# A change to a kernel

A Trainium2 kernel in raw Bass for eight cores. Each change is traced through the code before it is run; then its result is given, and at the end why.

## The inputs

From the reference program:

~~~python
D_MODEL = 1024
BATCH = 4
SEQ = 4096
DEPTH = 1
DEC_BATCH = 16
DEC_SEQ = 16
PAST_LEN = 4096
CHUNK = 64
D_MIX = D_MODEL
D_POOL = D_MIX // 2
D_CONV = D_MIX - D_POOL
POOL_WINDOWS = (2, 4, 8, 16)
N_POOL_GROUPS = len(POOL_WINDOWS)
POOL_GROUP = D_POOL // N_POOL_GROUPS
POOL_HIST = max(POOL_WINDOWS) - 1
CONV_WIDTH = 31
CONV_HIST = CONV_WIDTH - 1
D_IN = 2 * D_POOL + 3 * D_CONV
RMS_EPS = 1e-6
LN_EPS = 1e-5
kernel_name = "hymba_pool_conformer_stream"
def setup_inputs(seed: int = 0) -> dict:
    key = jax.random.key(seed)
    ks = jax.random.split(key, 16)
    f32 = jnp.float32
    nrm = lambda k, s: jax.random.normal(k, s, f32)
    return {
        'x_prompt': nrm(ks[0], (BATCH, SEQ, D_MODEL)),
        'x_sample': nrm(ks[1], (DEC_BATCH, DEC_SEQ, D_MODEL)),
        'cache_pool': nrm(ks[2], (DEPTH, DEC_BATCH, POOL_HIST, D_POOL)),
        'cache_conv': 0.5 * nrm(ks[3], (DEPTH, DEC_BATCH, CONV_HIST, D_CONV)),
        'norm_g': 1.0 + 0.05 * nrm(ks[4], (DEPTH, D_MODEL)),
        'w_in': nrm(ks[5], (DEPTH, D_MODEL, D_IN)) * D_MODEL ** -0.5,
        'pool_mix': nrm(ks[6], (DEPTH, N_POOL_GROUPS, POOL_GROUP, POOL_GROUP)) * POOL_GROUP ** -0.5,
        'pool_scale': 1.0 + 0.1 * nrm(ks[7], (DEPTH, D_POOL)),
        'dw_w': nrm(ks[8], (DEPTH, CONV_WIDTH, D_CONV)) * CONV_WIDTH ** -0.5,
        'dw_b': 0.02 * nrm(ks[9], (DEPTH, D_CONV)),
        'ln_g': 1.0 + 0.05 * nrm(ks[10], (DEPTH, D_CONV)),
        'ln_b': 0.02 * nrm(ks[11], (DEPTH, D_CONV)),
        'pw_w': nrm(ks[12], (DEPTH, D_CONV, D_CONV)) * D_CONV ** -0.5,
        'pw_b': 0.02 * nrm(ks[13], (DEPTH, D_CONV)),
        'w_out': nrm(ks[14], (DEPTH, D_MIX, D_MODEL)) * D_MIX ** -0.5,
        'final_g': 1.0 + 0.05 * nrm(ks[15], (D_MODEL,)),
    }
~~~

## The kernel

This version passes the check below. Parts that the changes do not touch are left out, as marked.

~~~python
import functools
from contextlib import ExitStack
import numpy as np
import concourse.bass as bass
import concourse.mybir as mybir
from concourse.bass_utils import run_bass_kernel_spmd
F32 = mybir.dt.float32
BF16 = mybir.dt.bfloat16
ALU = mybir.AluOpType
AF = mybir.ActivationFunctionType
class Sched:
    def __init__(self, nc):
        self.nc = nc
        self.ops = []
        self.last_w = {}
        self.readers = {}
        self.last_dma = {}
        self.cur_batch = {}
        self.batch_last = {}
        self.over = []
    def op(self, eng, fn, reads=(), writes=(), dma=None, batch=None):
        idx = len(self.ops)
        deps = set()
        for k in reads:
            if k in self.last_w:
                deps.add(self.last_w[k])
        for k in writes:
            if k in self.last_w:
                deps.add(self.last_w[k])
            deps.update(self.readers.get(k, ()))
            if k not in self.last_w:
                for new, olds in self.over:
                    if k.startswith(new):
                        for old in olds:
                            if old in self.last_w:
                                deps.add(self.last_w[old])
                            deps.update(self.readers.get(old, ()))
        same_batch = (batch is not None and self.cur_batch.get(dma) == batch)
        if dma is not None and dma in self.last_dma and not same_batch:
            deps.add(self.last_dma[dma])
        deps.discard(idx)
        self.ops.append(dict(eng=eng, fn=fn, deps=deps, dma=dma, batch=batch))
        if batch is not None:
            self.cur_batch[dma] = batch
            self.batch_last[(dma, batch)] = idx
        if dma is not None:
            self.last_dma[dma] = idx
        for k in writes:
            self.last_w[k] = idx
            self.readers[k] = set()
        for k in reads:
            self.readers.setdefault(k, set()).add(idx)
        return idx
    def emit(self, stack):
# ... lines 55 to 98 left out
        for st in cnt:
            nm = ('d_' + st[1]) if isinstance(st, tuple) else ('e_' + st)
            sems[st] = stack.enter_context(nc.semaphore(nm))
# ... lines 102 to 120 left out
NPH = 16
NQ = 4
TAU = 128
VT = 130
UT = 129
WINS = (2, 4, 8, 16)
NTAP = 31
NG = 64
GCH = 8
NCHUNK = 8
EPS_RMS = 1e-6
EPS_LN = 1e-5
NPP = 145
NHG = 4
NXA = 8
def build_program():
    nc = bass.Bass("TRN2", target_bir_lowering=False)
    def din(name, shape):
        return nc.dram_tensor(name, list(shape), F32, kind="ExternalInput").ap()
    def dout(name, shape):
        return nc.dram_tensor(name, list(shape), F32, kind="ExternalOutput").ap()
# ... lines 142 to 146 left out
    wout_d = din("w_out", (128, 8, 1024))
    pww_d = din("pw_w", (128, 4, 512))
# ... lines 149 to 153 left out
    pp_d = din("pp", (128, NPP))
    id_d = din("ident", (128, 128))
# ... lines 156 to 161 left out
    vd_d = nc.dram_tensor("vdram", [NQ, 512, 4 * VT], BF16, kind="Internal").ap()
    base = (nc.sbuf_base + 63) // 64 * 64
    top = nc.sbuf_usable_end
    with ExitStack() as st:
        def at(off, name, shape, dt):
            n = 1
            for s_ in shape[1:]:
                n *= s_
            n *= 2 if dt == BF16 else 4
            off = (off + 31) // 32 * 32
            assert base + off + n <= top, (name, base + off + n, top)
            return nc.alloc_sbuf_tensor_at(name, list(shape), dt, offset=base + off), off + n
        o = 0
        HT, o = at(o, "HT", (128, NQ, 8, 512), BF16)
        z_win = o
        WIN, o = at(o, "WIN", (128, 20, 1024), BF16)
        WOUT, z = at(z_win, "WOUT", (128, 8, 1024), BF16)
        PWW, z = at(z, "PWW", (128, 4, 512), BF16)
# ... lines 180 to 183 left out
        STG = {}
# ... lines 185 to 190 left out
        MIXC = [None, None]
# ... lines 192 to 195 left out
        U, o = at(o, "U", (128, 4, NPH, UT), F32)
# ... lines 197 to 199 left out
        XA = []
# ... lines 201 to 203 left out
        HG = []
# ... lines 205 to 217 left out
        SGC = [None, None]
# ... lines 219 to 222 left out
        VST = [None, None]
        VST[0], o = at(o, "VST0", (128, 4, 4, VT), BF16)
        VST[1], o = at(o, "VST1", (128, 4, 4, VT), BF16)
        TH = [None, None]
        TH[0], o = at(o, "TH0", (128, 512), F32)
        TH[1], o = at(o, "TH1", (128, 512), F32)
        SGP = [None] * 4
# ... lines 230 to 237 left out
        LT = [None, None, None]
# ... lines 239 to 243 left out
        WT = [None, None, None]
        for k in range(3):
            WT[k], o = at(o, "WT%d" % k, (128, 24, 128), BF16)
        WTAB = [None, None]
# ... lines 248 to 253 left out
        XR = [None] * 4
# ... lines 255 to 258 left out
        o = max(o, z)
        GB, o = at(o, "GB", (128, 1024), F32)
        LNG, z = at(o - 4096, "LNG", (128, 512), F32)
        LNB, z = at(z, "LNB", (128, 512), F32)
        STA, o = at(o, "STA", (64, 512), F32)
        STB, o = at(o, "STB", (64, 512), F32)
        FGB, z = at(z_win + 24576, "FGB", (128, 1024), F32)
        ID32, o = at(o, "ID32", (128, 128), F32)
        IDB, o = at(o, "IDB", (128, 128), BF16)
        PP, o = at(o, "PP", (128, NPP), F32)
        o = (o + 31) // 32 * 32
        NEGH, o = at(o, "NEGH", (128, 4), F32)
# ... lines 271 to 274 left out
        o = (o + 31) // 32 * 32
        IOT, o = at(o, "IOT", (128, 16), F32)
        CNT, o = at(o, "CNT", (128, 16), F32)
        INV, o = at(o, "INV", (128, 4, 16), F32)
# ... lines 279 to 295 left out
        PSB_ = [st.enter_context(nc.psum_tensor("PS%d" % s, [128, 512], F32)) for s in range(8)]
        PSH = [p.bitcast(BF16)[:] for p in PSB_]
        S = Sched(nc)
        k_win = ['WIN%d' % m for m in range(12)]
        k_u = ['U%dq%d' % (c, q) for c in range(4) for q in range(4)] + ['U%dh' % c for c in range(4)]
        k_a = ['XA%d' % k for k in range(NXA)] + ['HG%d' % k for k in range(NHG)] + ['PSA', 'PSB', 'PRS'] + \
            ['THH%d' % c for c in range(4)] + ['SGPH%d' % c for c in range(4)]
# ... lines 303 to 305 left out
        k_v1 = ['VST1c%d' % c for c in range(4)] + ['VST1h']
        k_h0 = ['HT%d' % p for p in range(4)]
        for p in range(8, 16):
            S.over.append(('HT%d' % p, ['STG%d' % m for m in (8, 9, 10, 11)]))
        for m in (12, 16):
            S.over.append(('WIN%d' % m, ['STG%d' % i for i in (0, 4, 1, 5)]))
        for q in range(4):
            S.over.append(('VS%d' % q, ['STG%d' % i for i in (2, 6, 3, 7)]))
        for new, olds in (
                ('WOUT', k_win), ('PWW', k_win), ('DWB', k_win),
                ('MIXC', ['VS%d' % q for q in range(4)]), ('CO', k_u),
                ('PL', k_a), ('PA', k_a), ('PB', k_a), ('SGC', ['PA', 'PB']),
# ... lines 318 to 320 left out
                ('WT', ['XA%d' % k for k in range(4, NXA)]),
                ('LNG', ['GB']), ('LNB', ['GB']), ('FGB', ['WIN12']),
                ('JUNKB', k_h0),
                ('MIXCH', k_h0), ('THLNO', k_h0), ('T16', [])):
# ... lines 325 to 327 left out
        def psum():
            while cnt['ps'] % 8 in held:
                cnt['ps'] += 1
            i = cnt['ps'] % 8
            cnt['ps'] += 1
            return i, 'PS%d' % i
        def r3(ap, a):
            return ap.rearrange("p (a b) -> p a b", a=a)
        def load(dst, src, key, chan, eng='sp', extra=()):
            S.op(eng, lambda e: e.dma_start(out=dst, in_=src), writes=[key] + list(extra), dma=chan)
        def act(out, in_, func, reads, writes, **kw):
            S.op('act', lambda e: e.activation(out=out, in_=in_, func=func, **kw), reads=reads, writes=writes)
        def tt(out, a, b, op, reads, writes, eng='dve'):
            S.op(eng, lambda e: e.tensor_tensor(out=out, in0=a, in1=b, op=op), reads=reads, writes=writes)
        def ts(out, a, s1, op0, reads, writes, s2=None, op1=None, eng='dve'):
            if op1 is None:
                S.op(eng, lambda e: e.tensor_scalar(out=out, in0=a, scalar1=s1, scalar2=None, op0=op0),
                     reads=reads, writes=writes)
            else:
                S.op(eng, lambda e: e.tensor_scalar(out=out, in0=a, scalar1=s1, scalar2=s2, op0=op0, op1=op1),
                     reads=reads, writes=writes)
        def stt(out, a, s, b, op0, op1, reads, writes):
            S.op('dve', lambda e: e.scalar_tensor_tensor(out=out, in0=a, scalar=s, in1=b, op0=op0, op1=op1),
                 reads=reads, writes=writes)
        def mm(out, lhsT, rhs, start, stop, reads, writes):
            S.op('pe', lambda e: e.matmul(out, lhsT=lhsT, rhs=rhs, start=start, stop=stop),
                 reads=reads, writes=writes)
        def tr(out, in_, ident, reads, writes):
            S.op('pe', lambda e: e.transpose(out=out, in_=in_, identity=ident), reads=reads, writes=writes)
        MU, MVB, MVA, MGP, MGC = 8, 0, 4, 12, 16
        wkey = {}
        def load_win(lo, hi, chan):
            for m in range(lo, hi):
                wkey[m] = 'WIN%d' % lo
            S.op('pool', lambda e: e.dma_start(out=WIN[:, lo:hi, :],
                                               in_=win_d[:, lo:hi].rearrange("p m k c -> p m (k c)")),
                 writes=['WIN%d' % lo], dma=chan)
        def stage_win(m, eng):
            load(STG[m][:], win_d[:, m].rearrange("p k c -> p (k c)"), 'STG%d' % m, 'w%d' % m, eng)
        def cast_win(m, eng):
            wkey[m] = 'WIN%d' % m
            S.op(eng, lambda e: e.tensor_copy(out=WIN[:, m, :], in_=STG[m][:]), reads=['STG%d' % m],
                 writes=['WIN%d' % m])
        def wk(m, k):
            return WIN[:, m, k * 128:(k + 1) * 128]
        xt_d = xp_d.rearrange("(t p) d -> p t d", p=NPH)
        def load_x(p, eng='sp'):
            s = p % NXA
            load(XA[s][:], xt_d[p], 'XA%d' % s, 'xa%d' % s, eng)
        def gain():
            S.op('dve', lambda e: e.memset(ONE[:], 1.0), writes=['ONE'])
            for hf in range(2):
                b, bk = psum()
                mm(PSB_[b][:], ONE[:], XH[0:1, hf * 512:(hf + 1) * 512], True, True, ['ONE', 'GROW'], [bk])
                act(GB[:, hf * 512:(hf + 1) * 512], PSB_[b][:], AF.Copy, [bk], ['GB'])
        hg_of = {}
        def stat(i, kind):
            c = i * 4 + kind
            return STAT[:, c:c + 1], 'ST%d' % c
        def rms(i, xt, xk, a, npart, junk, junkk):
            ss, ssk = stat(i, a)
            rs, rsk = stat(i, a + 1)
            S.op('act', lambda e: e.activation(out=junk, in_=xt, func=AF.Square, scale=1.0 / 32.0,
                                               accum_out=ss[0:npart, :]),
                 reads=[xk, 'STAT'], writes=[ssk, junkk])
            ts(ss[0:npart, :], ss[0:npart, :], EPS_RMS, ALU.add, [ssk], [ssk])
            tt(rs[0:npart, :], ss[0:npart, :], NEGH[0:npart, 0:1], ALU.pow, [ssk, 'NEGH', 'STAT'], [rsk], eng='pool')
            return rs, rsk
        def pre(p):
            n = 64 if p == 'h' else 128
            i = 16 if p == 'h' else p
            xt = XH[0:64, :] if p == 'h' else XA[p % NXA][:]
            xk = 'XH' if p == 'h' else 'XA%d' % (p % NXA)
            h = cnt['hg'] % NHG
            cnt['hg'] += 1
            rs, rsk = rms(i, xt, xk, 0, n, HG[h][0:n, :], 'HG%d' % h)
            hg_of[p] = h
            stt(HG[h][0:n, :], xt, rs[0:n, :], GB[0:n, :], ALU.mult, ALU.mult, [xk, rsk, 'GB'], ['HG%d' % h])
        def trans(p):
            n = 64 if p == 'h' else 128
            h = hg_of[p]
            b, bk = psum()
            for k in range(8):
                tr(PSH[b][:, k * n:(k + 1) * n], HG[h][0:n, k * 128:(k + 1) * 128], IDB[0:n, 0:n],
                   ['HG%d' % h, 'IDB'], [bk])
            if p == 'h':
                act(HTH[:], r3(PSH[b][:, 0:512], 8), AF.Copy, [bk], ['HTH'])
            else:
                q, pq = p // 4, p % 4
                act(HT[:, q, :, pq * 128:(pq + 1) * 128], r3(PSH[b], 8), AF.Copy, [bk], ['HT%d' % p])
        def proj(q, m):
            b, bk = psum()
            if q == 'h':
                n = 64 if m < 12 else 32
                for k in range(8):
                    mm(PSB_[b][:, 0:n], wk(m, k), HTH[:, k, 0:n], k == 0, k == 7, [wkey[m], 'HTH'], [bk])
            else:
                hk = ['HT%d' % (4 * q + j) for j in range(4)]
                for k in range(8):
                    mm(PSB_[b][:], wk(m, k), HT[:, q, k, :], k == 0, k == 7, [wkey[m]] + hk, [bk])
            return PSB_[b], bk
        def u_unit(q, c):
            acc, bk = proj(q, MU + c)
            if q == 'h':
                act(US[:, c, :, 16:32], r3(acc[:, 0:32], 2), AF.Copy, [bk], ['USn%d' % c])
                act(U[:, c, :, 0:1], acc[:, 32:64].rearrange("p (a b) -> p a b", b=2)[:, :, 1:2], AF.Copy,
                    [bk], ['U%dh' % c])
            else:
                act(U[:, c, 4 * q:4 * q + 4, 1:UT], r3(acc[:], 4), AF.Copy, [bk], ['U%dq%d' % (c, q)])
        def u_first():
            bs = [psum() for _ in range(4)]
            held.update(b for b, _ in bs)
            def tile(j):
                for c in range(4):
                    for k in range(8):
                        mm(PSB_[bs[c][0]][:, j * 128:(j + 1) * 128], wk(MU + c, k),
                           HT[:, 0, k, j * 128:(j + 1) * 128], k == 0, k == 7, [wkey[MU + c], 'HT%d' % j], [bs[c][1]])
            def out():
                for c in range(4):
                    act(U[:, c, 0:4, 1:UT], r3(PSB_[bs[c][0]][:], 4), AF.Copy, [bs[c][1]], ['U%dq0' % c])
                    held.discard(bs[c][0])
            return tile, out
        def v_unit(q, c):
            acc, bk = proj(q, MVB + c)
            if q == 'h':
                act(THH[:, c, :], acc[:, 0:64], AF.Tanh, [bk], ['THH%d' % c], scale=0.5)
                acc2, bk2 = proj(q, MVA + c)
                stt(VS32[:, c, :, 32:48], r3(THH[:, c, 0:32], 2), 1.0, r3(acc2[:, 0:32], 2), ALU.add, ALU.mult,
                    [bk2, 'THH%d' % c], ['VSn%d' % c])
                stt(VH[:, c, :, :], THH[:, c, 32:64].rearrange("p (a b) -> p a b", b=2), 1.0,
                    acc2[:, 32:64].rearrange("p (a b) -> p a b", b=2), ALU.add, ALU.mult,
                    [bk2, 'THH%d' % c], ['VH%d' % c])
                return
            t = cnt['th'] % 2
            cnt['th'] += 1
            act(TH[t][:], acc[:], AF.Tanh, [bk], ['TH%d' % t], scale=0.5)
            acc2, bk2 = proj(q, MVA + c)
            s = q % 2
            th3, ac3 = r3(TH[t][:], 4), r3(acc2[:], 4)
            stt(VST[s][:, c, :, 2:VT], th3, 1.0, ac3, ALU.add, ALU.mult, [bk2, 'TH%d' % t], ['VST%dc%d' % (s, c)])
            v32 = V32T[:, c, :].rearrange("p (t a) -> p a t", t=2)[:, 4 * q:4 * q + 4, :]
            stt(v32, th3[:, :, 126:128], 1.0, ac3[:, :, 126:128], ALU.add, ALU.mult,
                [bk2, 'TH%d' % t], ['V32T%d_%d' % (q, c)])
        def v_halo(q):
            s = q % 2
            S.op('pool', lambda e: e.tensor_copy(out=VST[s][:, :, :, 0:2], in_=VH[:, :, 4 * q:4 * q + 4, :]),
                 reads=['VH%d' % c for c in range(4)], writes=['VST%dh' % s])
        def v_shuffle(q):
            s = q % 2
            S.op('sp', lambda e: e.dma_start(
                out=vd_d[q].rearrange("(c p) x -> p c x", p=128), in_=VST[s][:].rearrange("p c a x -> p c (a x)")),
                reads=['VST%dc%d' % (s, c) for c in range(4)] + ['VST%dh' % s], writes=['VD%d' % q], dma='vw%d' % s)
            S.op('sp', lambda e: e.dma_start(
                out=VS[32 * q:32 * q + 32, :, :],
                in_=vd_d[q].rearrange("(g j) (a x) -> (j a) g x", j=8, a=4)),
                reads=['VD%d' % q], writes=['VS%d' % q], dma='vr%d' % s)
        def add(out, a, b, rd, wr):
            tt(out, a, b, ALU.add, rd, wr)
        def pool_init():
            for t, k in ((PA, 'PA'), (PB, 'PB')):
                S.op('dve', lambda e, t=t: e.memset(t[:, :, 0:1], 0.0), writes=[k])
        def pool_group(c):
            uk = ['U%dq%d' % (c, q) for q in range(4)] + ['U%dh' % c]
            u3 = U[:, c]
            bufs = [(PA[:], 'PA'), (PB[:], 'PB')]
# ... lines 493 to 495 left out
            def level(dst, dk, src, sk, k):
                add(dst[:, k:16, :], src[:, k:16, :], src[:, 0:16 - k, :], sk, [dk])
                add(dst[:, 0:k, 1:UT], src[:, 0:k, 1:UT], src[:, 16 - k:16, 0:TAU], sk, [dk])
            def last(src, sk):
                stt(PL[:, c, :, :], src[:, :, 1:UT], 1.0 / WINS[c], u3[:, :, 1:UT], ALU.mult, ALU.subtract,
                    sk + uk, ['PL%d' % c])
                tt(T16[:], src[:, :, 1:2].rearrange("p a b -> p (a b)"), INV[:, c, :], ALU.mult,
                   sk + ['INV%d' % c], ['T16'])
                tt(PL[:, c, :, 0:1].rearrange("p a b -> p (a b)"), T16[:],
                   u3[:, :, 1:2].rearrange("p a b -> p (a b)"), ALU.subtract, ['T16'] + uk, ['PL%d' % c])
# ... lines 506 to 514 left out
        def pool_sample():
            for m, w in enumerate(WINS):
                uk = ['USn%d' % m, 'USh%d' % m]
                us = US[:, m]
                src, sk = us, uk
                bufs = [(PSA, 'PSA'), (PSB, 'PSB')]
                k = 1
                n = 0
                lo = 16 - (w - 1)
                while k < w:
                    dst, dk = bufs[n % 2]
                    n += 1
                    lo += k
                    add(dst[:, :, lo:32], src[:, :, lo:32], src[:, :, lo - k:32 - k], sk, [dk])
                    src, sk = dst, [dk]
                    k *= 2
                assert lo == 16
                stt(r3(PLS[:, m, :], 2), src[:, :, 16:32], 1.0 / w, us[:, :, 16:32], ALU.mult, ALU.subtract,
                    sk + uk, ['PLS%d' % m])
        def gp_unit(q, c):
            acc, bk = proj(q, MGP + c)
            b, pk = psum()
            if q == 'h':
                act(SGPH[:, c, :], acc[:, 0:32], AF.Silu, [bk], ['SGPH%d' % c])
                mm(PSB_[b][:, 0:32], PMW[:, c, :], PLS[:, c, :], True, True, ['PMW', 'PLS%d' % c], [pk])
                stt(MIXPH[:, c, :], PSB_[b][:, 0:32], PP[:, c:c + 1], SGPH[:, c, :], ALU.mult, ALU.mult,
                    [pk, 'PP', 'SGPH%d' % c], ['MIXPH%d' % c])
                return
            s = cnt['sgp'] % 4
            cnt['sgp'] += 1
            act(SGP[s][:], acc[:], AF.Silu, [bk], ['SGP%d' % s])
            plq = PL[:, c, 4 * q:4 * q + 4, :].rearrange("p a b -> p (a b)")
            mm(PSB_[b][:], PMW[:, c, :], plq, True, True, ['PMW', 'PL%d' % c], [pk])
            stt(plq, PSB_[b][:], PP[:, c:c + 1], SGP[s][:], ALU.mult, ALU.mult,
                [pk, 'PP', 'SGP%d' % s], ['MIXP%d_%d' % (q, c)])
        def load_wt(ch):
            S.op('pool', lambda e: e.dma_start(out=WTAB[ch % 2][:].rearrange("p a b -> p (a b)"), in_=wt_d[:, ch, :]),
                 writes=['WTAB%d' % (ch % 2)], dma='wtab%d' % (ch % 2))
        def build_wt(ch):
            s = ch % 3
            for j in range(8):
                act(WT[s][:, :, j * 16:(j + 1) * 16], WTAB[ch % 2][:], AF.Copy, ['PP', 'WTAB%d' % (ch % 2)],
                    ['WT%d_%d' % (s, j)], scale=PP[:, 13 + j:14 + j])
            if ch + 2 < NCHUNK:
                load_wt(ch + 2)
        vsk = ['VS%d' % q for q in range(4)]
        def conv_chunk(ch):
            s = ch % 3
            for hf in range(2):
                b, bk = psum()
                for gl in range(4):
                    g = ch * 8 + hf * 4 + gl
                    for bb in range(3):
                        mm(PSB_[b][:, gl * 128:(gl + 1) * 128], VS[:, g, 2 - bb:2 - bb + 128],
                           WT[s][:, (hf * 4 + gl) * 3 + bb, :], bb == 0, bb == 2,
                           vsk + ['WT%d_%d' % (s, j) for j in range(8)], [bk])
                c0 = (ch * 8 + hf * 4) * 8
                tt(CO[:, :, c0:c0 + 32], PSB_[b][:].rearrange("p (c t) -> p t c", t=16),
                   DWB[:, c0:c0 + 32].unsqueeze(1).to_broadcast([128, 16, 32]),
                   ALU.add, [bk, 'DWB'], ['CO%d_%d' % (ch, hf)])
        cok = ['CO%d_%d' % (ch, hf) for ch in range(8) for hf in range(2)]
        def conv_sample(cs):
            for c in cs:
                dw = PP[:, 21 + 31 * c:21 + 31 * c + 31]
                for s in range(2):
                    row = VS32[:, c, s, 2:33]
                    win = bass.AP(row.tensor, row.offset, [list(row.ap[0]), [1, 16], [1, NTAP]])
                    tt(PRODS[:, s], win, dw.unsqueeze(1).to_broadcast([128, 16, NTAP]), ALU.mult,
                       ['VSn%d' % c, 'VSh%d' % c, 'PP'], ['PRS'])
                S.op('dve', lambda e, c=c: e.tensor_reduce(
                    out=COS[:, c, :], in_=PRODS[:].rearrange("p s t k -> p (s t) k"),
                    axis=mybir.AxisListType.X, op=ALU.add),
                    reads=['PRS'], writes=['CS%d' % c])
                ts(COS[:, c, :], COS[:, c, :], 0.5, ALU.mult, ['CS%d' % c, 'PP'], ['CS%d' % c],
                   s2=PP[:, 4 + c:5 + c], op1=ALU.add)
        def ln_stats(q):
            for p in range(4 * q, 4 * q + 4):
                S.op('dve', lambda e, p=p: e.bn_stats(out=BNS[:, p, :], in_=CO[:, p, :]),
                     reads=cok, writes=['BNS%d' % p])
            for p in range(4 * q, 4 * q + 4):
                S.op('dve', lambda e, p=p: e.bn_aggr(out=MV[:, p, :], in_=BNS[:, p, :]),
                     reads=['BNS%d' % p], writes=['MV%d' % q])
            ln_rs(MV[:, 4 * q:4 * q + 4, 1:2].rearrange("p a b -> p (a b)"), RLN[:, 4 * q:4 * q + 4], 'MV%d' % q,
                  'RLN%d' % q, 128, 4)
        def ln_rs(var, rs, mk, rk, n, w):
            ts(rs, var, EPS_LN, ALU.add, [mk], [rk])
            tt(rs, rs, NEGH[0:n, 0:w], ALU.pow, [rk, 'NEGH'], [rk], eng='pool')
        def ln_apply_p(q, pq):
            p = 4 * q + pq
            ln_tile(CO[:, p, :], MV[:, p, 0:1], RLN[:, p:p + 1], 128, LNO[:, pq, :], 'LNO%d' % pq,
                    cok + ['MV%d' % q], 'RLN%d' % q)
        def ln_apply(q):
            for pq in range(4):
                ln_apply_p(q, pq)
        def ln_h():
            b, bk = psum()
            for c in range(4):
                tr(PSB_[b][0:32, c * 128:(c + 1) * 128], COS[:, c, :], ID32[:], ['CS%d' % c, 'ID32'], [bk])
            S.op('dve', lambda e: e.bn_stats(out=BNS[0:32, 16, :], in_=PSB_[b][0:32, :]), reads=[bk], writes=['BNS16'])
            S.op('dve', lambda e: e.bn_aggr(out=MV[0:32, 16, :], in_=BNS[0:32, 16, :]), reads=['BNS16'],
                 writes=['MVh'])
            ln_rs(MV[0:32, 16, 1:2], RLN[0:32, 16:17], 'MVh', 'RLNh', 32, 1)
            ln_tile(PSB_[b][0:32, :], MV[0:32, 16, 0:1], RLN[0:32, 16:17], 32, LNOH[:], 'LNOH', [bk, 'MVh'], 'RLNh')
        def lno_trans_h():
            b, bk = psum()
            for c in range(4):
                tr(PSH[b][:, c * 32:(c + 1) * 32], LNOH[:, c * 128:(c + 1) * 128], IDB[0:32, 0:32],
                   ['LNOH', 'IDB'], [bk])
            act(LNOTH[:].rearrange("p a b -> p (a b)"), PSH[b][:, 0:128], AF.Copy, [bk], ['THLNO'])
        def ln_tile(src, mean, rs, n, dst, dk, rd, rk):
            t = cnt['lt'] % 3
            cnt['lt'] += 1
            lt, lk = LT[t][0:n, :], 'LT%d' % t
            stt(lt, src, mean, LNG[0:n, :], ALU.subtract, ALU.mult, rd + ['LNG'], [lk])
            stt(lt, lt, rs, LNB[0:n, :], ALU.mult, ALU.add, [lk, rk, 'LNB'], [lk])
            act(dst, lt, AF.Silu, [lk], [dk])
        def lno_trans(q):
            for cc in range(2):
                b, bk = psum()
                for c in range(2):
                    for pq in range(4):
                        tr(PSH[b][:, c * 512 + pq * 128:c * 512 + pq * 128 + 128],
                           LNO[:, pq, (cc * 2 + c) * 128:(cc * 2 + c + 1) * 128], IDB[:],
                           ['LNO%d' % pq, 'IDB'], [bk])
                act(LNOT[:, cc * 2:cc * 2 + 2, :].rearrange("p a b -> p (a b)"), PSH[b], AF.Copy, [bk],
                    ['LNOT%d' % cc])
        def pw(q):
            s = q if q == 'h' else q % 2
            n = 32 if q == 'h' else 512
            src = LNOTH if q == 'h' else LNOT
            for m in range(4):
                b, bk = psum()
                for c in range(4):
                    mm(PSB_[b][:, 0:n], PWW[:, c, m * 128:(m + 1) * 128], src[:, c, 0:n], c == 0, c == 3,
                       ['PWW', 'THLNO' if q == 'h' else 'LNOT%d' % (c // 2)], [bk])
                dst = MIXCH[:, m, :] if q == 'h' else MIXC[s][:, m, :]
                sg = SGCH[:, m, :] if q == 'h' else SGC[s][:, m, :]
                stt(dst, PSB_[b][:, 0:n], PP[:, 8 + m:9 + m], sg, ALU.add, ALU.mult,
                    [bk, 'PP', ('SGCH_%d' % m if q == 'h' else 'SGC%s_%d' % (s, m))], [('MIXCH_%d' % m if q == 'h' else 'MIXC%s_%d' % (s, m))] )
        def gc_unit(q, m):
            acc, bk = proj(q, MGC + m)
            if q == 'h':
                act(SGCH[:, m, :], acc[:, 0:32], AF.Silu, [bk], ['SGCH_%d' % m])
            else:
                act(SGC[q % 2][:, m, :], acc[:], AF.Silu, [bk], ['SGC%d_%d' % (q % 2, m)])
        def load_xr(p):
            s = p % 4
            load(XR[s][:], xt_d[p], 'XR%d' % s, 'xr%d' % s, 'sp')
        def out_mm(p, nh):
            b, bk = psum()
            n = 32 if p == 'h' else 128
            for e_ in range(8):
                if p == 'h':
                    lh = MIXPH[:, e_, :] if e_ < 4 else MIXCH[:, e_ - 4, :]
                    lk = 'MIXPH%d' % e_ if e_ < 4 else 'MIXCH_%d' % (e_ - 4)
                else:
                    q, pq = p // 4, p % 4
                    if e_ < 4:
                        lh, lk = PL[:, e_, p, :], 'MIXP%d_%d' % (q, e_)
                    else:
                        lh, lk = MIXC[q % 2][:, e_ - 4, pq * 128:(pq + 1) * 128], 'MIXC%d_%d' % (q % 2, e_ - 4)
                mm(PSB_[b][0:n, :], lh, WOUT[:, e_, nh * 512:(nh + 1) * 512], e_ == 0, e_ == 7, [lk, 'WOUT'], [bk])
            xr, xk = (XH[0:32, :], 'XH') if p == 'h' else (XR[p % 4][:], 'XR%d' % (p % 4))
            tt(xr[:, nh * 512:(nh + 1) * 512], PSB_[b][0:n, :], xr[:, nh * 512:(nh + 1) * 512], ALU.add,
               [bk, xk], [xk])
        def fin(p):
            n = 32 if p == 'h' else 128
            i = 16 if p == 'h' else p
            xr, xk = (XH[0:32, :], 'XH') if p == 'h' else (XR[p % 4][:], 'XR%d' % (p % 4))
            return rms(i, xr, xk, 2, n, JUNKB[0:n, :], 'JUNKB')
        def fin2(p, rs, rsk):
            n = 32 if p == 'h' else 128
            xr, xk = (XH[0:32, :], 'XH') if p == 'h' else (XR[p % 4][:], 'XR%d' % (p % 4))
            stt(xr, xr, rs[0:n, :], FGB[0:n, :], ALU.mult, ALU.mult, [xk, rsk, 'FGB'], [xk])
            if p == 'h':
                S.op('sp', lambda e: e.dma_start(out=ys_d, in_=xr), reads=[xk], writes=['o_ys'], dma='st_s')
            else:
                S.op('sp', lambda e: e.dma_start(
                    out=yp_d.rearrange("(t p) d -> p t d", p=NPH)[p], in_=xr),
                    reads=[xk], writes=['o_yp%d' % p], dma='st%d' % (p % 4))
        def state_rows(src, nrows, scale, dst, stg, stgk, reads, okey, chan):
            b, bk = psum()
            for c in range(4):
                tr(PSB_[b][0:nrows, c * 128:(c + 1) * 128], src(c), ID32[:], reads(c) + ['ID32'], [bk])
            act(stg[0:nrows, :], PSB_[b][0:nrows, :], AF.Copy, [bk], [stgk], scale=scale)
            S.op('sp', lambda e: e.dma_start(out=dst, in_=stg[0:nrows, :]), reads=[stgk], writes=[okey], dma=chan)
        def state_out(kind):
            if kind == 'ss_pool':
                for s in range(2):
                    state_rows(lambda c, s=s: US[:, c, s, 17:32], 15, 1.0, ss_pool_d[s * 15:(s + 1) * 15, :],
                               (STA, STB)[s], ('STA', 'STB')[s], lambda c: ['USn%d' % c], 'o_ssp%d' % s,
                               ('st_a', 'st_b')[s])
            elif kind == 'ss_conv':
                for s in range(2):
                    state_rows(lambda c, s=s: VS32[:, c, s, 18:48], 30, 0.5, ss_conv_d[s * 30:(s + 1) * 30, :],
                               (STA, STB)[s], ('STA', 'STB')[s], lambda c: ['VSn%d' % c, 'VSh%d' % c],
                               'o_ssc%d' % s, ('st_a', 'st_b')[s])
            elif kind == 'sp_pool':
                state_rows(lambda c: U[:, c, 1:16, TAU:UT].rearrange("p a b -> p (a b)"), 15, 1.0, sp_pool_d,
                           STA, 'STA', lambda c: ['U%dq%d' % (c, q) for q in range(4)], 'o_spp', 'st_a')
            else:
                state_rows(lambda c: V32T[:, c, 2:32], 30, 0.5, sp_conv_d, STB, 'STB',
                           lambda c: ['V32T%d_%d' % (q, c) for q in range(4)], 'o_spc', 'st_b')
        def cache_prep():
            for m in range(4):
                b, bk = psum()
                tr(PSB_[b][:, 0:30], STA[0:30, m * 128:(m + 1) * 128], ID32[0:30, 0:30], ['STA', 'ID32'], [bk])
                act(US[:, m, :, 1:16], r3(PSB_[b][:, 0:30], 2), AF.Copy, [bk], ['USh%d' % m])
            for c in range(4):
                b, bk = psum()
                tr(PSB_[b][:, 0:60], STB[0:60, c * 128:(c + 1) * 128], ID32[0:60, 0:60], ['STB', 'ID32'], [bk])
                act(VS32[:, c, :, 2:32], r3(PSB_[b][:, 0:60], 2), AF.Copy, [bk],
                    ['VSh%d' % c], scale=2.0)
        JUNKB = at(0, "JUNKB", (128, 1024), BF16)[0]
        S.op('pool', lambda e: e.memset(NEGH[:], -0.5), writes=['NEGH'])
        S.op('pool', lambda e: e.memset(STAT[:], 0.0), writes=['STAT'])
        load(ID32[:], id_d, 'ID32', 'c_id')
        load(XH[0:1, :], ng_d, 'GROW', 'c_gb', 'act')
        load_x(0)
        stage_win(8, 'act')
        stage_win(9, 'sp')
        stage_win(10, 'act')
        load_x(1)
        stage_win(11, 'sp')
        load_x(2)
        load_x(3)
        stage_win(0, 'sp')
        stage_win(4, 'sp')
        load_x(4)
        load_x(5)
        stage_win(1, 'sp')
        stage_win(5, 'sp')
        load_x(6)
        load_x(7)
        stage_win(2, 'sp')
        stage_win(6, 'sp')
        S.op('sp', lambda e: e.dma_start(out=PP[:], in_=pp_d), writes=['PP'], dma='c_pp')
        S.op('dve', lambda e: e.tensor_copy(out=IDB[:], in_=ID32[:]), reads=['ID32'], writes=['IDB'])
        gain()
        load(XH[:], xh_d, 'XH', 'c_xh', 'sp', ['GROW'])
        stage_win(3, 'sp')
        stage_win(7, 'sp')
        load(STA[0:30, :], cpool_d, 'STA', 'c_sta')
        load(STB[0:60, :], cconv_d, 'STB', 'c_stb')
        S.op('pool', lambda e: e.iota(IOT[:], [[1, 16]], base=0, channel_multiplier=0,
                                      allow_small_or_imprecise_dtypes=True), writes=['IOT'])
        utile, uout = u_first()
        pre(0)
        pre(1)
        cast_win(8, 'dve')
        cast_win(9, 'dve')
        trans(0)
        pre(2)
        cast_win(10, 'dve')
        cast_win(11, 'dve')
        trans(1)
        utile(0)
        pre(3)
        cast_win(0, 'pool')
        cast_win(4, 'pool')
        trans(2)
        utile(1)
        for p in range(8, 12):
            load_x(p)
        pre(4)
        cast_win(1, 'pool')
        cast_win(5, 'pool')
        trans(3)
        utile(2)
        pre(5)
        utile(3)
        uout()
        trans(4)
        v_unit(0, 0)
        pre(6)
        cast_win(2, 'pool')
        cast_win(6, 'pool')
        trans(5)
        v_unit(0, 1)
        pre(7)
        cast_win(3, 'pool')
        cast_win(7, 'pool')
        for p in range(12, 16):
            load_x(p)
        trans(6)
        v_unit(0, 2)
        pre('h')
        trans(7)
        v_unit(0, 3)
        pre(8)
        trans('h')
        u_unit(1, 0)
        for c in range(4):
            u_unit('h', c)
        for c in range(4):
            v_unit('h', c)
        v_halo(0)
        v_shuffle(0)
        S.op('pool', lambda e: e.dma_start(out=PMW[:], in_=pmw_d), writes=['PMW'], dma='wpm')
        load_win(12, 16, 'wgp')
        load_win(16, 20, 'wgc')
        pre(9)
        trans(8)
        u_unit(1, 1)
        pre(10)
        trans(9)
        u_unit(1, 2)
        pre(11)
        trans(10)
        u_unit(1, 3)
        pre(12)
        trans(11)
        cache_prep()
        pre(13)
        u_unit(2, 0)
        trans(12)
        pre(14)
        u_unit(2, 1)
        trans(13)
        pre(15)
        u_unit(2, 2)
        trans(14)
        u_unit(2, 3)
        v_halo(1)
        v_unit(1, 0)
        trans(15)
        v_unit(1, 1)
        pool_sample()
        ts(CNT[:], IOT[:], PP[:, 12:13], ALU.add, ['IOT', 'PP'], ['CNT'], s2=1.0, op1=ALU.add)
        for m, w in enumerate(WINS):
            ts(INV[:, m, :], CNT[:], float(w), ALU.min, ['CNT'], ['INV%d' % m])
            S.op('dve', lambda e, m=m: e.reciprocal(out=INV[:, m, :], in_=INV[:, m, :]),
                 reads=['INV%d' % m], writes=['INV%d' % m])
        for c in (3, 2, 1, 0):
            u_unit(3, c)
            conv_sample((c,))
        state_out('ss_pool')
        for c in range(4):
            gp_unit('h', c)
        for c in range(4):
            gc_unit('h', c)
        load_wt(0)
        load_wt(1)
        pool_init()
        pg = iter([x for c in (3, 2, 1, 0) for x in pool_group(c)])
        def pooling(n):
            for _ in range(n):
                f = next(pg, None)
                if f is not None:
                    f()
        v_unit(1, 2)
        pooling(1)
        v_unit(1, 3)
        v_shuffle(1)
        pooling(1)
        load(LNG[:], rows_d[0:1, :].partition_broadcast(128), 'LNG', 'c_gb')
        load(LNB[:], rows_d[1:2, :].partition_broadcast(128), 'LNB', 'c_pp')
        state_out('ss_conv')
        v_halo(2)
        for c in range(4):
            v_unit(2, c)
            if c in (0, 2):
                build_wt(c // 2)
            pooling(1)
        v_shuffle(2)
        v_halo(3)
        for c in range(4):
            v_unit(3, c)
            if c == 0:
                build_wt(2)
            pooling(1)
        v_shuffle(3)
        S.op('pool', lambda e: e.dma_start(out=PWW[:], in_=pww_d), writes=['PWW'], dma='wpm')
        S.op('pool', lambda e: e.dma_start(out=WOUT[:], in_=wout_d), writes=['WOUT'], dma='wgp')
        load(DWB[:], rows_d[2:3, :].partition_broadcast(128), 'DWB', 'c_sta')
        for q in range(4):
            gp_unit(q, 3)
            pooling(1)
        state_out('sp_pool')
        for q in range(4):
            gp_unit(q, 2)
            pooling(1)
        pooling(20)
        ch = 0
        for c in (1, 0):
            for q in range(4):
                conv_chunk(ch)
                if ch + 3 < NCHUNK:
                    build_wt(ch + 3)
                ch += 1
                gp_unit(q, c)
        load(FGB[:], fg_d.partition_broadcast(128), 'FGB', 'c_stb')
        for p in range(4):
            load_xr(p)
        ln_stats(0)
        for m in range(4):
            gc_unit(0, m)
        ln_apply(0)
        ln_h()
        state_out('sp_conv')
        ln_stats(1)
        for m in range(4):
            gc_unit(1, m)
        lno_trans(0)
        pw(0)
        lno_trans_h()
        pw('h')
        ln_apply_p(1, 0)
        ln_apply_p(1, 1)
        pend = None
        def fin_pend():
            fin2(*pend)
            if pend[0] != 'h' and pend[0] + 4 < NPH:
                load_xr(pend[0] + 4)
        for q in range(4):
            for pq in range(4):
                p = 4 * q + pq
                out_mm(p, 0)
                if pend is not None:
                    fin_pend()
                out_mm(p, 1)
                pend = (p,) + fin(p)
                if q < 2:
                    gc_unit(q + 2, pq)
                if pq == 2 and q < 3:
                    lno_trans(q + 1)
                if q < 3 and pq < 2:
                    ln_apply_p(q + 1, pq + 2)
                if q < 2 and pq == 1:
                    ln_stats(q + 2)
                if q < 2 and pq >= 2:
                    ln_apply_p(q + 2, pq - 2)
            if q == 1:
                out_mm('h', 0)
                fin_pend()
                out_mm('h', 1)
                pend = ('h',) + fin('h')
            if q < 3:
                pw(q + 1)
        fin_pend()
        outs = ['o_ys', 'o_ssp0', 'o_ssp1', 'o_ssc0', 'o_ssc1', 'o_spp', 'o_spc']
        outs += ['o_yp%d' % p for p in range(NPH)]
        S.op('sp', None, reads=outs)
        info = S.emit(st)
        info['sbuf'] = base + o_end
        info['top'] = top
    return nc, info
_CACHE = {}
def _get_program():
    if 'nc' not in _CACHE:
        _CACHE['nc'], _CACHE['info'] = build_program()
    return _CACHE['nc']
def _pack_pp(inp, pos0):
    pp = np.zeros((128, NPP), np.float32)
    def col4(v):
        return np.ascontiguousarray(np.asarray(v, np.float32).reshape(4, 128).T)
    pp[:, 0:4] = col4(inp['pool_scale'][0])
    pp[:, 4:8] = col4(inp['dw_b'][0])
    pp[:, 8:12] = col4(inp['pw_b'][0])
    pp[:, 12] = pos0
    r = np.arange(128)
    pp[r, 13 + (r % 32) // 4] = 0.5
    dw = np.asarray(inp['dw_w'][0], np.float32)
# ... lines 978 to 1046 left out
~~~

## The check

Each version is built for the chip and then run in the instruction-level simulator with its race detector on. The run must end, and the outputs must be finite and agree with the reference within bounds. A version can fail by a data race, a semaphore race, a deadlock, NaN or inf, wrong values, a read of memory that it has not written, or a refusal by the build. The simulator fills memory that was never written with NaN and refuses most reads of bytes that still belong to an earlier tile. The race detector takes semaphore waits and drains, with what follows from them, as order. Queue order serves between TensorE's matmuls and transposes, except in the row-tile case below; on another engine it does not order a compute instruction's write after an earlier compute instruction's read, whatever the distance. It also counts as data races, when nothing orders them, two engines on one PSUM bank and 32-partition quadrant, reads included; two matmuls from different row tiles of one tiling mode into one bank and quadrant; and two Pool instructions in which different Q7 cores both read or both write the same 16 partitions, the cores being counted from each operand's start partition. A wait on an engine's compute instruction covers its earlier compute instructions. Most reads of SBUF or PSUM bytes last written under another tensor's name are refused, padding included.

## Change 1, to the kernel above

~~~diff
--- before.py
+++ after.py
@@ -379,7 +379,8 @@
             for hf in range(2):
                 b, bk = psum()
                 mm(PSB_[b][:], ONE[:], XH[0:1, hf * 512:(hf + 1) * 512], True, True, ['ONE', 'GROW'], [bk])
-                act(GB[:, hf * 512:(hf + 1) * 512], PSB_[b][:], AF.Copy, [bk], ['GB'])
+                S.op('dve', lambda e, b=b, hf=hf: e.tensor_copy(out=GB[:, hf * 512:(hf + 1) * 512], in_=PSB_[b][:]),
+                     reads=[bk], writes=['GB'])
         hg_of = {}
         def stat(i, kind):
             c = i * 4 + kind
@@ -434,17 +435,19 @@
                     [bk], ['U%dh' % c])
             else:
                 act(U[:, c, 4 * q:4 * q + 4, 1:UT], r3(acc[:], 4), AF.Copy, [bk], ['U%dq%d' % (c, q)])
-        def u_first():
+        def u_tiles(q):
             bs = [psum() for _ in range(4)]
             held.update(b for b, _ in bs)
-            def tile(j):
-                for c in range(4):
+            def tile(j, cs=(0, 1, 2, 3)):
+                for c in cs:
                     for k in range(8):
                         mm(PSB_[bs[c][0]][:, j * 128:(j + 1) * 128], wk(MU + c, k),
-                           HT[:, 0, k, j * 128:(j + 1) * 128], k == 0, k == 7, [wkey[MU + c], 'HT%d' % j], [bs[c][1]])
+                           HT[:, q, k, j * 128:(j + 1) * 128], k == 0, k == 7, [wkey[MU + c], 'HT%d' % (4 * q + j)],
+                           [bs[c][1]])
             def out():
                 for c in range(4):
-                    act(U[:, c, 0:4, 1:UT], r3(PSB_[bs[c][0]][:], 4), AF.Copy, [bs[c][1]], ['U%dq0' % c])
+                    act(U[:, c, 4 * q:4 * q + 4, 1:UT], r3(PSB_[bs[c][0]][:], 4), AF.Copy, [bs[c][1]],
+                        ['U%dq%d' % (c, q)])
                     held.discard(bs[c][0])
             return tile, out
         def v_unit(q, c):
@@ -728,117 +731,106 @@
         JUNKB = at(0, "JUNKB", (128, 1024), BF16)[0]
         S.op('pool', lambda e: e.memset(NEGH[:], -0.5), writes=['NEGH'])
         S.op('pool', lambda e: e.memset(STAT[:], 0.0), writes=['STAT'])
-        load(ID32[:], id_d, 'ID32', 'c_id')
+        S.op('pool', lambda e: e.iota(IOT[:], [[1, 16]], base=0, channel_multiplier=0,
+                                      allow_small_or_imprecise_dtypes=True), writes=['IOT'])
         load(XH[0:1, :], ng_d, 'GROW', 'c_gb', 'act')
+        load(ID32[:], id_d, 'ID32', 'c_id', 'act')
         load_x(0)
-        stage_win(8, 'act')
+        stage_win(8, 'sp')
         stage_win(9, 'sp')
-        stage_win(10, 'act')
         load_x(1)
+        stage_win(10, 'sp')
         stage_win(11, 'sp')
         load_x(2)
         load_x(3)
-        stage_win(0, 'sp')
-        stage_win(4, 'sp')
-        load_x(4)
-        load_x(5)
-        stage_win(1, 'sp')
-        stage_win(5, 'sp')
-        load_x(6)
-        load_x(7)
-        stage_win(2, 'sp')
-        stage_win(6, 'sp')
-        S.op('sp', lambda e: e.dma_start(out=PP[:], in_=pp_d), writes=['PP'], dma='c_pp')
+        for m in (0, 4, 1, 5, 2, 6, 3, 7):
+            stage_win(m, 'sp')
         S.op('dve', lambda e: e.tensor_copy(out=IDB[:], in_=ID32[:]), reads=['ID32'], writes=['IDB'])
         gain()
         load(XH[:], xh_d, 'XH', 'c_xh', 'sp', ['GROW'])
-        stage_win(3, 'sp')
-        stage_win(7, 'sp')
+        for p in range(4, 8):
+            load_x(p)
+        S.op('sp', lambda e: e.dma_start(out=PP[:], in_=pp_d), writes=['PP'], dma='c_pp')
         load(STA[0:30, :], cpool_d, 'STA', 'c_sta')
         load(STB[0:60, :], cconv_d, 'STB', 'c_stb')
-        S.op('pool', lambda e: e.iota(IOT[:], [[1, 16]], base=0, channel_multiplier=0,
-                                      allow_small_or_imprecise_dtypes=True), writes=['IOT'])
-        utile, uout = u_first()
+        utile, uout = u_tiles(0)
         pre(0)
-        pre(1)
         cast_win(8, 'dve')
         cast_win(9, 'dve')
+        pre(1)
         trans(0)
-        pre(2)
+        utile(0, (0, 1))
         cast_win(10, 'dve')
         cast_win(11, 'dve')
+        pre(2)
         trans(1)
-        utile(0)
+        utile(0, (2, 3))
         pre(3)
-        cast_win(0, 'pool')
-        cast_win(4, 'pool')
         trans(2)
         utile(1)
+        trans(3)
+        utile(2)
+        utile(3)
+        uout()
         for p in range(8, 12):
             load_x(p)
+        for m in (0, 4, 1, 5, 2, 6, 3, 7):
+            cast_win(m, 'pool')
+        for c in range(4):
+            v_unit(0, c)
+        pre('h')
         pre(4)
-        cast_win(1, 'pool')
-        cast_win(5, 'pool')
-        trans(3)
-        utile(2)
+        trans('h')
         pre(5)
-        utile(3)
-        uout()
-        trans(4)
-        v_unit(0, 0)
-        pre(6)
-        cast_win(2, 'pool')
-        cast_win(6, 'pool')
-        trans(5)
-        v_unit(0, 1)
-        pre(7)
-        cast_win(3, 'pool')
-        cast_win(7, 'pool')
-        for p in range(12, 16):
-            load_x(p)
-        trans(6)
-        v_unit(0, 2)
-        pre('h')
-        trans(7)
-        v_unit(0, 3)
-        pre(8)
-        trans('h')
-        u_unit(1, 0)
-        for c in range(4):
-            u_unit('h', c)
         for c in range(4):
             v_unit('h', c)
         v_halo(0)
         v_shuffle(0)
+        utile, uout = u_tiles(1)
+        trans(4)
+        pre(6)
+        trans(5)
+        utile(0)
+        pre(7)
+        trans(6)
+        utile(1)
+        for p in range(12, 16):
+            load_x(p)
+        pre(8)
+        trans(7)
+        utile(2)
+        pre(9)
+        utile(3)
+        uout()
         S.op('pool', lambda e: e.dma_start(out=PMW[:], in_=pmw_d), writes=['PMW'], dma='wpm')
         load_win(12, 16, 'wgp')
         load_win(16, 20, 'wgc')
-        pre(9)
         trans(8)
-        u_unit(1, 1)
+        for c in range(4):
+            u_unit('h', c)
         pre(10)
         trans(9)
-        u_unit(1, 2)
         pre(11)
         trans(10)
-        u_unit(1, 3)
+        cache_prep()
         pre(12)
         trans(11)
-        cache_prep()
+        u_unit(2, 0)
         pre(13)
-        u_unit(2, 0)
+        u_unit(2, 1)
         trans(12)
         pre(14)
-        u_unit(2, 1)
+        u_unit(2, 2)
         trans(13)
         pre(15)
-        u_unit(2, 2)
+        u_unit(2, 3)
         trans(14)
-        u_unit(2, 3)
         v_halo(1)
         v_unit(1, 0)
         trans(15)
+        conv_sample((0,))
         v_unit(1, 1)
+        conv_sample((1,))
         pool_sample()
         ts(CNT[:], IOT[:], PP[:, 12:13], ALU.add, ['IOT', 'PP'], ['CNT'], s2=1.0, op1=ALU.add)
         for m, w in enumerate(WINS):
@@ -847,12 +839,12 @@
                  reads=['INV%d' % m], writes=['INV%d' % m])
         for c in (3, 2, 1, 0):
             u_unit(3, c)
-            conv_sample((c,))
+            if c >= 2:
+                for i in (3 - c, 5 - c):
+                    gp_unit('h', i)
+                    gc_unit('h', i)
+        conv_sample((2, 3))
         state_out('ss_pool')
-        for c in range(4):
-            gp_unit('h', c)
-        for c in range(4):
-            gc_unit('h', c)
         load_wt(0)
         load_wt(1)
         pool_init()
@@ -884,8 +876,6 @@
                 build_wt(2)
             pooling(1)
         v_shuffle(3)
-        S.op('pool', lambda e: e.dma_start(out=PWW[:], in_=pww_d), writes=['PWW'], dma='wpm')
-        S.op('pool', lambda e: e.dma_start(out=WOUT[:], in_=wout_d), writes=['WOUT'], dma='wgp')
         load(DWB[:], rows_d[2:3, :].partition_broadcast(128), 'DWB', 'c_sta')
         for q in range(4):
             gp_unit(q, 3)
@@ -895,6 +885,8 @@
             gp_unit(q, 2)
             pooling(1)
         pooling(20)
+        S.op('pool', lambda e: e.dma_start(out=PWW[:], in_=pww_d), reads=['VS3'], writes=['PWW'], dma='wpm')
+        S.op('pool', lambda e: e.dma_start(out=WOUT[:], in_=wout_d), reads=['VS3'], writes=['WOUT'], dma='wgp')
         ch = 0
         for c in (1, 0):
             for q in range(4):
@@ -913,14 +905,16 @@
         ln_h()
         state_out('sp_conv')
         ln_stats(1)
-        for m in range(4):
+        for m in range(3):
             gc_unit(1, m)
         lno_trans(0)
+        gc_unit(1, 3)
         pw(0)
         lno_trans_h()
         pw('h')
         ln_apply_p(1, 0)
         ln_apply_p(1, 1)
+        ln_apply_p(1, 2)
         pend = None
         def fin_pend():
             fin2(*pend)
@@ -936,21 +930,23 @@
                 pend = (p,) + fin(p)
                 if q < 2:
                     gc_unit(q + 2, pq)
+                if pq == 1 and q < 3:
+                    lno_trans(q + 1)
                 if pq == 2 and q < 3:
-                    lno_trans(q + 1)
-                if q < 3 and pq < 2:
-                    ln_apply_p(q + 1, pq + 2)
+                    pw(q + 1)
+                if q < 3 and pq == 0:
+                    ln_apply_p(q + 1, 3)
                 if q < 2 and pq == 1:
                     ln_stats(q + 2)
                 if q < 2 and pq >= 2:
                     ln_apply_p(q + 2, pq - 2)
+                if q < 2 and pq == 3:
+                    ln_apply_p(q + 2, 2)
             if q == 1:
                 out_mm('h', 0)
                 fin_pend()
                 out_mm('h', 1)
                 pend = ('h',) + fin('h')
-            if q < 3:
-                pw(q + 1)
         fin_pend()
         outs = ['o_ys', 'o_ssp0', 'o_ssp1', 'o_ssc0', 'o_ssc1', 'o_spp', 'o_spc']
         outs += ['o_yp%d' % p for p in range(NPH)]
~~~

### Trace

1. Hunks in order.
- `gain`: the PSUM to `GB` evacuation moves from ACT to DVE, on banks 0 and 1.
- `u_first` becomes `u_tiles(q)`: four held banks, a column subset `cs`, and keys `HT%d' % (4 * q + j)` and `U%dq%d`.
- Prologue: iota first, ID32 on the ACT queue, all STG loads on SP, and `load_x(4..7)` after `gain`.
- Main sequence: all eight pool casts precede `v_unit(0, ·)`. `pre('h')`, `trans('h')` and the h units move, `u_tiles(1)` replaces `u_unit(1, c)`, and `cache_prep` moves earlier. This touches HG, XA, HT, HTH, VST0 and PSUM.
- `conv_sample` is split into 0, 1 and (2, 3). The h gates go inside the loop over c. This touches PRS, CS, SGPH, MIXPH and SGCH.
- PWW and WOUT loads move behind pooling and gain `reads=['VS3']`.
- Tail: `gc_unit(1, 3)` follows `lno_trans(0)`, and `ln_apply_p`, `lno_trans` and `pw` shift inside the output loop. This touches LNO, LNOT, SGC and MIXC.

2. `gain`. The lambda binds `b=b, hf=hf`, so late binding cannot swap banks. DVE may read fp32 PSUM and write fp32 SBUF. `reads=[bk], writes=['GB']` keeps the matmul to copy edge, and the reader `stt` in `pre` names `GB`. `XH` is then reloaded with the extra write `GROW`, which picks up the matmul readers of `GROW`. In `gain`, ACT no longer touches these banks. How `emit` turns a DVE to DVE edge into a wait is left out, but the edge is recorded.

3. `u_tiles(0)` banks. After `gain` the counter is 2, so `bs` is banks 2, 3, 4, 5, all held. `trans(0)` takes 6, `trans(1)` 7, `trans(2)` 0 (counter 8), `trans(3)` 1. No held bank is handed out. `out()` discards all four after recording its ACT copies. The next user of such a bank depends on that reader through its `PS` key.

4. Accumulation in a held bank. Does `utile(0, (2, 3))` or a later j destroy a partial sum? `start` clears the written bits of the whole bank in the written quadrants, not the data. Each 128-column group runs k = 0..7 before another group starts in that bank, so a finished group is only read afterwards. Trips: j=0 with c=0,1; j=0 with c=2,3; then j=1, 2, 3 with all c. All sixteen groups are written before `uout()`, so no column of the evacuated banks lacks a value.

5. `wkey` and weights. `utile(0, (0, 1))` needs `wkey[8]` and `wkey[9]`; `cast_win(8)` and `cast_win(9)` stand before it. `utile(0, (2, 3))` follows casts 10 and 11. `v_unit(0, c)` needs 0..7, and the loop `for m in (0, 4, 1, 5, 2, 6, 3, 7): cast_win(m, 'pool')` stands immediately before it. No KeyError and no read of an unwritten WIN row.

6. HT keys. `utile(1)` reads HT1 after `trans(1)`; `utile(2)` and `utile(3)` follow `trans(3)`. For q=1: `trans(4)`, `trans(5)`, then `utile(0)` reads HT4. `utile(1)` reads HT5, `utile(2)` reads HT6 and comes after `trans(7)`, and `utile(3)` reads HT7. The output slice `4 * q:4 * q + 4` is 4..7 with keys `U%dq1`, the same bytes and names as the removed `u_unit(1, c)`.

7. HG slots. The `pre` order is 0,1,2,3,h,4,5,6,7,8,9,10,11,12,13,14,15, giving slots 0,1,2,3,0,1,2,3,0,1,2,3,0,1,2,3,0. Is a slot refilled before its transpose is recorded?
- `pre('h')` reuses 0 after `trans(0)`; `pre(4)` after `trans(1)`; `pre(5)` after `trans(2)`; `pre(6)` after `trans(3)`.
- `pre(7)` follows `trans('h')`; `pre(8)` follows `trans(4)`; `pre(9)` follows `trans(5)`; `pre(10)` follows `trans(6)`; `pre(11)` follows `trans(7)`.
- `pre(12)` follows `trans(8)`; `pre(13)` follows `trans(9)`; `pre(14)` follows `trans(10)`; `pre(15)` follows `trans(11)`.

Every transpose reads its own data.

8. XA slots. `load_x(8..11)` refills slots 0..3 after `pre(0..3)`. `load_x(12..15)` refills 4..7 and comes after `pre(7)`. The loads of 4..7 precede `pre(4)`. The WAR edges go by the `XA` keys.

9. Overlaid STG buffers. `S.over` sees only accesses recorded before the first write of the new key, so every cast must be recorded earlier. `VS0` is first written in `v_shuffle(0)`, after all pool casts. `WIN12` and `WIN16` come later still. `HT8` is written by `trans(8)`, after casts 8..11. All closed by program order.

10. `u_tiles(1)` holds four banks only across `trans(4..7)` and the utile calls, which have four free banks to rotate through. Nothing there runs `proj`. `held` is empty again before `trans(8)`.

11. h path. `trans('h')` writes HTH before `v_unit('h', c)` and before the later `u_unit('h', c)`. `v_halo(0)` needs VH, written by `v_unit('h', c)`. `cache_prep` fills US columns 1..15 and VS32 columns 2..31 before `conv_sample((0,))` and `pool_sample`. US columns 16..31 come from `u_unit('h')`, earlier. PP is loaded in the prologue.

12. `conv_sample` and the h gates. Channels 0, 1, then (2, 3) cover all four; PRODS is guarded by `PRS`. The indices `(3 - c, 5 - c)` give 0,2 for c=3 and 1,3 for c=2. `gp_unit('h', i)` reads PLS, written in `pool_sample`, and PMW. PA, PB and PL overlay k_a, which holds PRS, THH and SGPH. Their first write is `pool_init` or later, behind every one of those uses. Could SGPH share bytes with PRS, now that their order changes? Those allocation lines are left out. Each has its own key in k_a and the printed entries give no overlay between them, so the printed text shows no conflict.

13. PWW and WOUT. WOUT covers WIN rows 0..7 and PWW rows 8..9; the last readers, `v_unit(3, c)` and `u_unit(3, c)`, are recorded before. The first readers are `pw(0)` and `out_mm(0, 0)`, afterwards. `VS3` was written by `v_shuffle(3)`, so the added dependency points backwards. Could the pool queue deadlock? Every edge made by `op` points to a smaller index and each queue keeps program order, so no cycle forms. The MIXC overlay also collects these new `VS3` readers, which only adds order.

14. Tail, LNO and LNOT. Before the loop, tiles 0, 1, 2 of q=1 are applied, after `lno_trans(0)` read LNO. q=0: pq0 applies (1,3); pq1 runs `lno_trans(1)`, after `pw(0)` has read LNOT, then `ln_stats(2)`; pq2 runs `pw(1)` and applies (2,0); pq3 applies (2,1) and (2,2). q=1: pq0 applies (2,3), pq1 transposes 2, pq2 runs `pw(2)`, with (3,0), then (3,1) and (3,2). q=2: (3,3), transpose 3, `pw(3)`. q=3 does none. All four tiles are present at each transpose, and LNOT is consumed before it is rewritten.

15. SGC and MIXC parity. `gc_unit(2, pq)` in q=0 writes SGC0 after `pw(0)` read it. `pw(1)` reads SGC1, complete through `gc_unit(1, 3)`. In q=1, `gc_unit(3, pq)` writes SGC1 after `pw(1)`, and `pw(2)` reads SGC0. `pw(q + 1)` at pq=2 writes the other MIXC than the one `out_mm` still reads at pq=3; the old contents belonged to q-1, whose `out_mm` calls are recorded.

16. LNOT's first write now precedes `gc_unit(1, 3)`, which reads HT4..7 and WIN16. LNOT's placement is left out; no printed overlay ties it to those bytes, so no fault can be shown.

17. Queue moves. Channels `c_id` and `w8` change issuing engine but each still has a single user there. ID32 reaches the IDB copy through its key. No new tile is allocated, so space is unchanged.

18. Weighing. No fault is established. The riskiest new access is `pw(q + 1)` at pq=2 writing MIXC while block q is still being output, closed by `MIXC[s]` with `s = q % 2`. Next is the HG rotation, closed by `pre(7)` standing after `trans('h')`. The remaining doubt is unseen overlays around SGPH, PRS and LNOT. The forecast is that it passes.

Verdict before the run: it passes the check (chance of passing: 88 in 100).

### Result

The version passed the check. It also gave the right result on a Trainium2 chip.

## Why change 1 passed

A near version read memory that it had not written, or went out of bounds:

~~~text
RuntimeError: Attempt to read data for sbuf tensor PB_80 (id: 43) accessed memory that's potentially conflicting with
  - PRODS_75 (line 173, 
~~~

From that version to this one:

~~~diff
--- before.py
+++ after.py
@@ -829,5 +829,7 @@
         v_unit(1, 0)
         trans(15)
+        conv_sample((0,))
         v_unit(1, 1)
+        conv_sample((1,))
         pool_sample()
         ts(CNT[:], IOT[:], PP[:, 12:13], ALU.add, ['IOT', 'PP'], ['CNT'], s2=1.0, op1=ALU.add)
@@ -838,7 +840,9 @@
         for c in (3, 2, 1, 0):
             u_unit(3, c)
-            gp_unit('h', c)
-            gc_unit('h', c)
-        conv_sample((0, 1))
+            if c >= 2:
+                for i in (3 - c, 5 - c):
+                    gp_unit('h', i)
+                    gc_unit('h', i)
+        conv_sample((2, 3))
         state_out('ss_pool')
         load_wt(0)
@@ -856,5 +860,4 @@
         v_shuffle(1)
         pooling(1)
-        conv_sample((2, 3))
         load(LNG[:], rows_d[0:1, :].partition_broadcast(128), 'LNG', 'c_gb')
         load(LNB[:], rows_d[1:2, :].partition_broadcast(128), 'LNB', 'c_pp')
~~~

`PRODS` and `PB` share SBUF bytes: the message names the pair, and `k_a`, which holds `PRS`, is listed as the old users of `PB`. The overlay table in `op` works one way. It adds edges to `PRS` when `PB` is first written, and adds none when `PRS` is written after `PB` exists.

In the passing version `conv_sample((2, 3))` stands before `state_out('ss_pool')` and `pool_init()`. Every write of `PRODS` is therefore recorded before the memset that first writes `PB`, and that memset waits for all of them. The kernel before the change had the same protection: `conv_sample((c,))` ran inside the `u_unit(3, c)` loop, ahead of `pool_init()`.

The near version kept `conv_sample((2, 3))` after `v_shuffle(1)` and `pooling(1)`, when `pool_init()` and some pooling steps had already been recorded. `PRODS` then wrote over bytes of `PB`, and a later read of `PB` met bytes last written under the other name. The reading instruction is likely one of the pooling adds or `last`; the message is cut off before it. The check states the rule: most reads of SBUF or PSUM bytes last written under another tensor's name are refused. The passing version also gave the right result on the chip.

The trace in hindsight. The forecast was right. Step 12 decided it: `PRS` is in `k_a`, and "Their first write is `pool_init` or later, behind every one of those uses". The near version's message confirms that this position matters. Step 18 nevertheless ranked the `MIXC` write in `pw(q + 1)` as the riskiest access.

Step 17 is incomplete: `w10` also moves from the ACT queue to SP. Step 3 takes the bank counter as starting at 0, in a left-out line. Steps 12 and 16 rest on left-out placements of `SGPH` and `LNOT`; the pass settles those doubts for the checked run.

To carry over. When a call that writes scratch is moved in a kernel whose overlay dependencies are added only at the new tensor's first write, check that every use of the old tensor is still recorded before that first write, here `pool_init()`.
